# A change to a kernel

A Trainium2 kernel in raw Bass. Each change is traced through the code before it is run; then its result is given, and at the end why.

## The inputs

From the reference program:

~~~python
D_MODEL = 1024
BATCH = 1
SEQ = 1024
DEPTH = 1
DEC_BATCH = 8
DEC_SEQ = 1
PAST_LEN = 8192
PAGE_SIZE = 128
MIX_WIDTH = D_MODEL
HGRN_WIDTH = MIX_WIDTH // 2
HGRN_HEADS = 4
HGRN_DK = HGRN_WIDTH // HGRN_HEADS
HGRN_DV = HGRN_WIDTH // HGRN_HEADS
HGRN_CHUNK = 64
POOL_WIDTH = MIX_WIDTH - HGRN_WIDTH
POOL_WINDOWS = (2, 4, 8, 16)
POOL_GROUPS = len(POOL_WINDOWS)
POOL_GROUP_DIM = POOL_WIDTH // POOL_GROUPS
POOL_STATE = max(POOL_WINDOWS) - 1
IN_PROJ = 4 * HGRN_WIDTH + POOL_WIDTH
MEM_LEN = 256
X_HEADS = 4
X_HEAD_DIM = D_MODEL // X_HEADS
D_FF = -(-8 * D_MODEL // (3 * 256)) * 256
EPS = 1e-6
kernel_name = "hgrn2_pool_hybrid_decode_step"
_drawn_inputs = setup_inputs
def setup_inputs(seed: int = 0) -> dict:
    key = jax.random.key(seed)
    ks = jax.random.split(key, 24)
    f32 = jnp.float32
    nrm = lambda k, s, sc: jax.random.normal(k, s, f32) * sc
    gain = lambda k, s: 1.0 + 0.02 * jax.random.normal(k, s, f32)
    return {
        "x_prompt": nrm(ks[0], (BATCH, SEQ, D_MODEL), 1.0),
        "x_sample": nrm(ks[1], (DEC_BATCH, DEC_SEQ, D_MODEL), 1.0),
        "mem_prompt": nrm(ks[2], (BATCH, MEM_LEN, D_MODEL), 1.0),
        "state_hgrn": nrm(ks[3], (DEPTH, DEC_BATCH, HGRN_HEADS, HGRN_DK, HGRN_DV), 0.3),
        "state_pool": nrm(ks[4], (DEPTH, DEC_BATCH, POOL_STATE, POOL_WIDTH), 1.0),
        "cache_mem_k": nrm(ks[5], (DEPTH, DEC_BATCH, MEM_LEN, X_HEADS, X_HEAD_DIM), 1.0),
        "cache_mem_v": nrm(ks[6], (DEPTH, DEC_BATCH, MEM_LEN, X_HEADS, X_HEAD_DIM), 1.0),
        "g_mix": gain(ks[7], (DEPTH, D_MODEL)),
        "w_in": nrm(ks[8], (DEPTH, D_MODEL, IN_PROJ), D_MODEL ** -0.5),
        "hgrn_lb": nrm(ks[9], (DEPTH + 1, HGRN_WIDTH), 0.1),
        "hgrn_norm": gain(ks[10], (DEPTH, HGRN_WIDTH)),
        "pool_mix": nrm(ks[11], (DEPTH, POOL_GROUPS, POOL_GROUP_DIM, POOL_GROUP_DIM), POOL_GROUP_DIM ** -0.5),
        "pool_scale": gain(ks[12], (DEPTH, POOL_WIDTH)),
        "w_out": nrm(ks[13], (DEPTH, MIX_WIDTH, D_MODEL), MIX_WIDTH ** -0.5),
        "g_mem": gain(ks[14], (DEPTH, D_MODEL)),
        "w_mem_kv": nrm(ks[15], (DEPTH, D_MODEL, 2 * D_MODEL), D_MODEL ** -0.5),
        "g_cross": gain(ks[16], (DEPTH, D_MODEL)),
        "w_cq": nrm(ks[17], (DEPTH, D_MODEL, D_MODEL), D_MODEL ** -0.5),
        "w_co": nrm(ks[18], (DEPTH, D_MODEL, D_MODEL), D_MODEL ** -0.5),
        "g_ffn": gain(ks[19], (DEPTH, D_MODEL)),
        "w_ffn_in": nrm(ks[20], (DEPTH, D_MODEL, 2 * D_FF), D_MODEL ** -0.5),
        "w_ffn_out": nrm(ks[21], (DEPTH, D_FF, D_MODEL), D_FF ** -0.5),
        "g_final": gain(ks[22], (D_MODEL,)),
    }
def setup_inputs(seed=0):
    import zlib
    import numpy as np
    out = dict(_drawn_inputs(seed))
    spreads = {}
    factors = {'hgrn_norm': 8.0,
     'pool_scale': 5.286,
     'g_mem': 2.876,
     'g_cross': 8.0,
     'g_ffn': 4.561,
     'g_final': 2.816}
    for name, (base, spread) in spreads.items():
        noise = np.random.default_rng([zlib.crc32(name.encode()), seed]).standard_normal(out[name].shape)
        drawn = base * np.exp(spread * noise) if base else spread * noise
        out[name] = __import__('jax').numpy.asarray(drawn.astype(out[name].dtype))
    for name, factor in factors.items():
        out[name] = (out[name] * factor).astype(out[name].dtype)
    return out
~~~

## The kernel

This version passes the check below. Parts that the changes do not touch are left out, as marked.

~~~python
from contextlib import ExitStack
import numpy as np
import concourse.bass as bass
from concourse import mybir
from concourse.alu_op_type import AluOpType as ALU
ACT = mybir.ActivationFunctionType
F32 = mybir.dt.float32
F32R = mybir.dt.float32r
I32 = mybir.dt.int32
AX_X = mybir.AxisListType.X
P = 128
D = 1024
KB = D // P
TP = 1024
NS = 8
T = TP + NS
CH = 344
NC = T // CH
H = 4
W = 512
C = 64
MID = (C - 1) // 2
PAIRS = TP // (2 * C)
# ... lines 24 to 29 left out
GROUPS = ((0, 8), (8, 8), (16, 6))
# ... lines 31 to 36 left out
        self.name, self.stripes, self.chunks, self.gain = name, stripes, chunks, gain
        self.first = self.done = self.scaled = None
def make_phases():
    ph = [Phase("qfi", 12, NC, 0), Phase("gu", 8, NC, 0), Phase("out", 8, NC, None), Phase("cq", 8, NC, 1),
          Phase("kv", 16, 1, None), Phase("co", 8, NC, None)]
    for f0, fb in GROUPS:
        ph += [Phase(f"in{f0}", 2 * fb, NC, 2), Phase(f"down{f0}", 8, NC, None)]
    n, done, scaled = 0, 4, 0
    for p in ph:
        p.first, p.done, p.scaled = n, done, scaled
# ... lines 47 to 50 left out
def hybrid_layer(nc, t):
    t = {name: ap[0] if name in PER_LAYER else ap for name, ap in t.items()}
    phases = make_phases()
    ph = {p.name: p for p in phases}
    after = {a.name: b for a, b in zip(phases, phases[1:])}
    with ExitStack() as ctx:
# ... lines 57 to 67 left out
        x_hi = put("x_hi", [P, KB, T], F32R)
        x_lo = put("x_lo", [P, KB, T], F32R)
        raw = put("raw", [P, 2, KB, P])
        w_hi = [put(f"w_hi{s}", [P, KB, P], F32R) for s in range(2)]
        w_lo = [put(f"w_lo{s}", [P, KB, P], F32R) for s in range(2)]
        ident = put("ident", [P, P])
# ... lines 74 to 91 left out
        Z = T * 4
        proj = put("proj", [P, 20, T], at=r0)
        q_, f_, i_, g_, u_ = (proj[:, 4 * n:4 * n + 4, :] for n in range(5))
        y_lo = put("y_lo", [P, KB, T], F32R, at=r0)
        y_hi = put("y_hi", [P, KB, T], F32R, at=r0 + 8 * Z)
# ... lines 97 to 124 left out
        o_lo = put("o_lo", [P, KB, T], F32R, at=r0)
        o_hi = put("o_hi", [P, KB, T], F32R, at=r0 + 8 * Z)
# ... lines 127 to 150 left out
        so = put("so", [NS * H, D], at=r2)
# ... lines 152 to 154 left out
        s_lo = put("s_lo", [P, KB, T], F32R, at=r0)
        s_hi = put("s_hi", [P, KB, T], F32R, at=r0 + 8 * Z)
# ... lines 157 to 165 left out
        pm = ctx.enter_context(nc.psum_tensor("pm", [P, 8, 512], F32))
        bank = [pm[:, b, :] for b in range(8)]
# ... lines 168 to 171 left out
        hi_made = sem("hi_made")
        lo_made = sem("lo_made")
        mm_done = sem("mm_done")
        evac = sem("evac")
        const_in = sem("const_in")
        gmix_in = sem("gmix_in")
        setup = sem("setup")
# ... lines 179 to 181 left out
        x_split = sem("x_split")
# ... lines 183 to 185 left out
        rb_made = sem("rb_made")
# ... lines 187 to 232 left out
        yb_made = sem("yb_made")
        xsum = sem("xsum")
        xh_made = sem("xh_made")
        xl_made = sem("xl_made")
# ... lines 237 to 242 left out
        mem_step = sem("mem_step")
# ... lines 244 to 259 left out
        pv_out = sem("pv_out")
# ... lines 261 to 275 left out
        so_made = sem("so_made")
# ... lines 277 to 279 left out
        s_made = sem("s_made")
# ... lines 281 to 292 left out
        def stripe_src(p, j, s):
# ... lines 294 to 307 left out
            else:
                f0 = int(name[4:])
                fb = dict(GROUPS)[f0]
# ... lines 311 to 314 left out
        def _(sp):
            def load_stripe(p, i, s, wait=True):
# ... lines 317 to 319 left out
                kb = v.shape[1]
                src = v[:, :, bass.ds(i * step + (off + extra), P)]
                sp.dma_start(raw[:, s, 0:kb, :], src).then_inc(raw_in[s], 16)
            for n in range(9):
                src = t["x_prompt"][0, n * P:(n + 1) * P, :] if n < 8 else t["x_sample"].rearrange("b o d -> (b o) d")
# ... lines 325 to 343 left out
            for p in phases:
# ... lines 345 to 351 left out
                if p.name == "out":
                    sp.wait_ge(o_done, PAIRS + 2)
                    sp.wait_ge(S0_made, PAIRS + 1)
# ... lines 355 to 363 left out
                if p.name == "cq":
                    sp.wait_ge(mm_done, p.done)
# ... lines 366 to 375 left out
                if p.name == "kv":
                    k_rows = t["cache_mem_k"].rearrange("b m h d -> (b m) (h d)")
                    v_rows = t["cache_mem_v"].rearrange("b m h d -> (b m) (h d)")
                    sp.wait_ge(mem_step, 6)
# ... lines 380 to 412 left out
        def nxt(p, i, s, last):
            if s == 0:
                return p, i, 1
            if not last:
# ... lines 417 to 425 stand in the diff
        def _(pool):
            pool.memset(ident[:, :], 0.0).then_inc(setup, 1)
            pool.wait_ge(setup, 1)
            pool.affine_select(out=ident[:, :], in_=ident[:, :], compare_op=ALU.not_equal, fill=1.0, base=0,
                               pattern=[[-1, P]], channel_multiplier=1).then_inc(setup, 1)
            pool.memset(ones[:, :], 1.0).then_inc(setup, 1)
            pool.memset(cmaskf[:, :], 1.0).then_inc(setup, 1)
            pool.wait_ge(setup, 4)
            pool.affine_select(out=cmaskf[:, :], in_=cmaskf[:, :], compare_op=ALU.is_ge, fill=0.0, base=0,
                               pattern=[[1, P]], channel_multiplier=-1).then_inc(setup, 1)
            pool.wait_ge(setup, 5)
            pool.memset(cmaskf[0:C, C:P], 0.0).then_inc(setup, 1)
            pool.wait_ge(setup, 6)
            pool.tensor_copy(cmask[:, :], cmaskf[:, :]).then_inc(setup, 1)
            pool.memset(keep[:, :], 1.0).then_inc(setup, 1)
            pool.wait_ge(setup, 8)
            pool.memset(keep[:, :].rearrange("p (n c) -> p n c", c=C)[:, :, 0:1], 0.0).then_inc(setup, 1)
            pool.memset(eps[:, :], EPS).then_inc(setup, 1)
            pool.memset(pad[:, :], 0.0).then_inc(sq_made, 2)
            def gain_stripe(p, i, s):
                pool.wait_ge(raw_in[s], p.first * 8 + 16 * i + 16)
                g = gains[:, p.gain, :].unsqueeze(2).to_broadcast([P, KB, P])
                pool.tensor_tensor(raw[:, s, :, :], raw[:, s, :, :], g, ALU.mult).then_inc(gain_on, 1)
            def v_copy(i, s):
                p_ = 2 * i + s
                pool.wait_ge(evac, ph["gu"].done)
                pool.wait_ge(turned, p_ + 1)
                pool.tensor_copy(hg["iv"][:, :, :], i_[:, :, bass.ds(p_ * P, P)]).then_inc(iv_made, 1)
            def pooling():
# ... lines 455 to 459 left out
                pool.wait_ge(evac, ph["out"].done)
                pool.wait_ge(o_done, PAIRS + 2)
                pool.wait_ge(u_turned, 1)
                for g, w in enumerate(POOLW):
# ... lines 464 to 472 left out
                    pool.tensor_tensor(u_[:, g, 0:TP], cur, u_[:, g, 0:TP], ALU.subtract).then_inc(pooled, 1)
                    pool.wait_ge(pooled, g + 1)
            def final_squares():
                pool.wait_ge(s_made, 3 * FB)
                pool.memset(sqfin[:, :], 0.0).then_inc(fsq_added, 1)
                def body(i, last):
                    for s in range(2):
                        for c in range(NC):
                            e = 6 * i + 3 * s + c
                            a = acc[:, bass.ds(2 * i + s, 1), c * CH:(c + 1) * CH].squeeze(1)
                            pool.wait_ge(evac, p.done + e + 1)
                            pool.wait_ge(fsq_added, e + 1)
                            pool.tensor_tensor(fp[:, c % 2, :], a, a, ALU.mult).then_inc(fsq_made, 1)
                            pool.wait_ge(fsq_made, e + 1)
# ... lines 487 to 492 stand in the diff
                pool.wait_ge(smask_made, 1)
                for b in range(NS):
                    last = pool.memset(smask[:, b, b * H:(b + 1) * H], 1.0)
                last.then_inc(smask_made, 1)
                with pool.Fori(0, NS) as n:
# ... lines 498 to 502 left out
            def squares(p, i, s, c):
                e = 6 * i + 3 * s + c
                at = 0 if p.name == "out" else 8 * NC
                slot = (3 * s + c) % 2
                pool.wait_ge(xsum, at + e + 1)
                pool.wait_ge(setup, 10)
# ... lines 509 to 513 left out
            for p in phases:
                if p.name == "out":
                    pooling()
                if p.name in ("out", "co"):
                    pool.wait_ge(evac, p.done + 1)
                    pool.memset(sqacc[:, :], 0.0).then_inc(pool_zero, 1)
                    pool.wait_ge(pool_zero, 1 if p.name == "out" else 2)
                    def body(i, last):
                        if last:
                            gain_stripe(after[p.name], 0, 0)
                        for s in range(2):
                            for c in range(NC):
# ... lines 526 to 531 stand in the diff
                if p.gain is None:
                    continue
                if p is phases[0]:
                    pool.wait_ge(gmix_in, 16)
                ahead = p.name in ("cq", "in0")
                if ahead:
                    gain_stripe(p, 0, 1)
                with pool.Fori(1 if ahead else 0, p.stripes // 2) as i:
# ... lines 540 to 544 left out
        def _(act):
            def split_hi(p, i, s, free):
                act.wait_ge(raw_in[s], p.first * 8 + 16 * i + 16)
# ... lines 548 to 551 left out
                act.activation(w_hi[s][:, :, :], raw[:, s, :, :], ACT.Copy).then_inc(hi_made, 1)
            def split_next(p, i, s, last):
                n = nxt(p, i, s, last)
                if n:
                    split_hi(*n, free=p.done + 2 * p.chunks * i + s * p.chunks)
            split_hi(phases[0], 0, 0, None)
            act.wait_ge(chain, 1)
            act.wait_ge(setup, 10)
# ... lines 560 to 566 left out
            act.wait_ge(x_sq, 9)
            act.wait_ge(o_out, 1)
            act.preload_act_table_set(LN_EXP)
# ... lines 570 to 581 stand in the diff
                if i == 4:
                    act.wait_ge(evac, p.done + 24)
                    act.activation(f_, f_, ACT.Sigmoid, scale=-1.0).then_inc(k_act, 1)
# ... lines 585 to 623 left out
            def mixer_end():
                act.wait_ge(evac, ph["gu"].done + 4 * NC)
                act.activation(g_, g_, ACT.Sigmoid).then_inc(g_act, 1)
                act.wait_ge(past_turned, 1)
                act.wait_ge(o_done, PAIRS + 2)
# ... lines 629 to 655 left out
                for g in range(H):
                    for c in range(NC):
# ... lines 658 to 660 left out
                        act.activation(y_hi[:, 4 + g, c * CH:(c + 1) * CH], bank[3 + e % 3][:, 0:CH], ACT.Copy,
                                       scale=pscale[:, g:g + 1]).then_inc(yb_hi, 1)
            def norm_factors(n):
                act.preload_act_table_set(LN_EXP)
                act.wait_ge(sq_wide, n)
                r3_ = rb[:, :].rearrange("p (c n) -> p c n", c=NC)
                act.wait_ge(evac, ph["cq"].done if n == 1 else ph["in0"].done)
# ... lines 668 to 678 stand in the diff
                    if n:
                        act.wait_ge(mem_sq, n)
                    act.activation(mjunk[:, :], mtok[:, n, :], ACT.Square,
                                   accum_out=ss[:, 9 + n:10 + n]).then_inc(mem_sq, 1)
                act.wait_ge(mem_sq, 2)
                act.activation(rtok[:, 9:11], ss[:, 9:11], ACT.Ln, scale=1.0 / D, bias=eps[:, 0:1]).then_inc(mem_sq, 1)
                act.wait_ge(mem_sq, 3)
                act.activation(rtok[:, 9:11], rtok[:, 9:11], ACT.Exp, scale=-0.5).then_inc(mem_sq, 1)
            def q_block(n):
                if not isinstance(n, int) or n:
                    act.wait_ge(sc_done, n)
                act.wait_ge(evac, ph["kv"].done)
# ... lines 691 to 699 left out
            def sample_q(b):
                if not isinstance(b, int):
                    act.wait_ge(sq_w, b)
                act.wait_ge(evac, ph["kv"].done)
                act.activation(qcol[:, :].unsqueeze(2), qT[:, :, bass.ds(TP + b, 1)], ACT.Copy).then_inc(qc_made, 1)
            def keys_values(p):
                sample_q(0)
                def body(i, last):
                    split_next(p, i, 0, last)
                    if not last:
                        sample_q(i + 1)
                    split_next(p, i, 1, last)
                pairs(act, p, body)
            def attention():
# ... lines 714 to 716 left out
                def body(n, more):
                    if more:
                        q_block(n + 1)
                    act.wait_ge(pt_done, n + 1)
                    act.wait_ge(pv_done, n + 1)
                    act.activation(prT[:, :, :], wide(2).rearrange("p (k c) -> p k c", k=KB), ACT.Copy).then_inc(pt_out, 1)
                    if more:
                        exps(n + 1)
                with act.Fori(0, PAIRS - 1) as n:
                    body(n, True)
                body(PAIRS - 1, False)
# ... lines 728 to 730 left out
                               bias=sst[:, 1:2], accum_out=sst[:, 2:3]).then_inc(sex, 1)
            for p in phases[2:]:
# ... lines 733 to 742 stand in the diff
                    act.wait_ge(sv_done, 2 * NS + 1)
# ... lines 744 to 761 stand in the diff
            act.wait_ge(fsum, 1)
            for rows, cols in ((P, slice(0, 8)), (NS, slice(8, 9))):
# ... lines 764 to 771 left out
        def _(dve):
            dve.memset(ss[:, :], 1.0).then_inc(chain, 1)
            dve.memset(fac[:, 1:16], 0.0).then_inc(evac, 4)
            dve.memset(rtok[:, :], 0.0).then_inc(o_out, 1)
            dve.memset(fac[:, 0:1], 0.0).then_inc(pv_out, 1)
            def split_lo(n_):
                p, i, s = n_
                dve.wait_ge(hi_made, p.first + 2 * i + s + 1)
                dve.tensor_tensor(w_lo[s][:, :, :], raw[:, s, :, :], w_hi[s][:, :, :].bitcast(F32),
                                  ALU.subtract).then_inc(lo_made, 1)
            for n in range(9):
                cols = P if n < 8 else NS
                dve.wait_ge(x_turned, n + 1)
                src = wide(3 + 2 * (n % 2)).rearrange("p (k c) -> p k c", k=KB)[:, :, 0:cols]
                h_, l_ = x_hi[:, :, n * P:n * P + cols], x_lo[:, :, n * P:n * P + cols]
# ... lines 787 to 795 stand in the diff
            dve.tensor_tensor(lbt[:, :, :], lbt[:, :, :], lbw[:, 2:3, :].to_broadcast([P, 2, H]),
                              ALU.subtract).then_inc(chain, 1)
# ... lines 798 to 803 left out
            dve.wait_ge(rb_made, 1)
            def plain_evac(p, i, s, c, dst):
                dve.wait_ge(mm_done, p.done + 6 * i + 3 * s + c + 1)
                dve.tensor_tensor(dst, bank[c][:, 0:CH], rb[:, c * CH:(c + 1) * CH], ALU.mult).then_inc(evac, 1)
            def qfi_body(i, last):
                p = ph["qfi"]
                for s in range(2):
                    for c in range(NC):
# ... lines 812 to 820 stand in the diff
                n = 2 * i + s
                dve.wait_ge(lf_made, n + 1)
# ... lines 823 to 826 left out
                dve.tensor_tensor(flat(hg["lf"]).rearrange("p (n c) -> p n c", c=C),
                                  b4[:, :, C - 1:C].to_broadcast([P, 8, C]), b4, ALU.subtract).then_inc(e_made, 1)
                dve.tensor_tensor(flat(hg["d"]).rearrange("p (n c) -> p n c", c=C), b4,
                                  b4[:, :, MID:MID + 1].to_broadcast([P, 8, C]), ALU.subtract).then_inc(d_made, 1)
            def weigh(i, s):
                n = 2 * i + s
                qv, kv = q_[:, :, bass.ds(n * P, P)], f_[:, :, bass.ds(n * P, P)]
                e3 = hg["e3a" if s == 0 else "e3b"]
                dve.wait_ge(exp_e, n + 1)
                dve.tensor_tensor(hg["e4"][:, :, :], hg["e4"][:, :, :], kv, ALU.mult).then_inc(kn_made, 1)
# ... lines 837 to 840 left out
                dve.tensor_tensor(hg["e2"][:, :, :], hg["e2"][:, :, :], kv, ALU.mult).then_inc(qk_made, 1)
# ... lines 842 to 888 left out
            def mixer_end():
# ... lines 890 to 892 left out
                for b in range(NS):
                    so, sn, at_b = s_old[b % 2], s_new[b % 2], slice(TP + b, TP + b + 1)
# ... lines 895 to 905 left out
                    dve.tensor_tensor(sn[:, :, :], sn[:, :, :], so[:, :, :], ALU.add).then_inc(new_made, 1)
                dve.wait_ge(past_made, 1)
                dve.wait_ge(u_turned, 1)
                for g, w in enumerate(POOLW):
# ... lines 910 to 915 left out
                    dve.scalar_tensor_tensor(us, psums[:, g, :], 1.0 / w, us, ALU.mult, ALU.subtract).then_inc(spooled, 1)
# ... lines 917 to 920 left out
                for h in range(H):
# ... lines 922 to 927 left out
                    dve.tensor_copy(y_hi[:, h, :], o).then_inc(y_step, 1)
                    dve.wait_ge(y_step, 3 * h + 3)
                    dve.tensor_tensor(y_lo[:, h, :], o, y_hi[:, h, :].bitcast(F32), ALU.subtract).then_inc(ya_made, 1)
                for g in range(H):
                    for c in range(NC):
                        e = 3 * g + c
                        dve.wait_ge(yb_hi, e + 1)
                        dve.scalar_tensor_tensor(y_lo[:, 4 + g, c * CH:(c + 1) * CH], bank[3 + e % 3][:, 0:CH],
                                                 pscale[:, g:g + 1], y_hi[:, 4 + g, c * CH:(c + 1) * CH].bitcast(F32),
                                                 ALU.mult, ALU.subtract).then_inc(yb_made, 1)
            def residual(p):
                at = 0 if p.name == "out" else 8 * NC
                def body(i, last):
                    for s in range(2):
                        for c in range(NC):
                            e = 6 * i + 3 * s + c
                            xn = xnew[:, (3 * s + c) % 2, :]
                            xh = x_hi[:, bass.ds(2 * i + s, 1), c * CH:(c + 1) * CH].squeeze(1)
                            xl = x_lo[:, bass.ds(2 * i + s, 1), c * CH:(c + 1) * CH].squeeze(1)
                            dve.wait_ge(sq_made, at + e + 1)
                            dve.wait_ge(mm_done, p.done + e + 1)
                            dve.tensor_tensor(xn, bank[c][:, 0:CH], xh.bitcast(F32), ALU.add).then_inc(evac, 1)
                            dve.wait_ge(evac, p.done + e + 1)
                            dve.tensor_tensor(xn, xn, xl.bitcast(F32), ALU.add).then_inc(xsum, 1)
                            dve.wait_ge(xsum, at + e + 1)
                            dve.tensor_scalar(xh, xn, 1.0, None, ALU.mult).then_inc(xh_made, 1)
                            dve.wait_ge(xh_made, at + e + 1)
                            dve.tensor_tensor(xl, xn, xh.bitcast(F32), ALU.subtract).then_inc(xl_made, 1)
                            if c == 0:
                                n = nxt(p, i, s, last)
                                if n:
# ... lines 959 to 964 stand in the diff
                        for c in range(NC):
# ... lines 966 to 974 stand in the diff
                        dve.wait_ge(mem_step, 3)
                    dve.tensor_tensor(mf[:, :, :], wide(3 + 2 * n).rearrange("p (k c) -> p k c", k=KB),
                                      gmem[:, :].unsqueeze(2).to_broadcast([P, KB, P]), ALU.mult).then_inc(mem_step, 1)
                    dve.wait_ge(mem_step, 3 * n + 1)
                    mh, ml = m_hi[:, :, n * P:(n + 1) * P], m_lo[:, :, n * P:(n + 1) * P]
                    dve.tensor_copy(mh, mf[:, :, :]).then_inc(mem_step, 1)
                    dve.wait_ge(mem_step, 3 * n + 2)
                    dve.tensor_tensor(ml, mf[:, :, :], mh.bitcast(F32), ALU.subtract).then_inc(mem_step, 1)
# ... lines 983 to 985 left out
            def keys_values(p):
                def sample_scores(i, s):
# ... lines 988 to 990 left out
                    dve.wait_ge(setup, 10)
# ... lines 992 to 995 left out
                    last.then_inc(ssx_made, 1)
                    dve.wait_ge(ssx_made, 2 * i + s + 1)
# ... lines 998 to 1006 stand in the diff
                                          ALU.mult).then_inc(evac, 1)
                pairs(dve, p, body)
# ... lines 1009 to 1020 left out
            def attention():
# ... lines 1022 to 1033 left out
                def outputs_(n):
                    dve.wait_ge(pv_done, n + 2)
                    src = wide(4).rearrange("p (k c) -> p k c", k=KB)
                    oh = o_hi[:, :, bass.ds(n * P, P)]
                    dve.tensor_scalar(oh, src, 1.0, None, ALU.mult).then_inc(pv_hi, 1)
                    dve.wait_ge(pv_hi, n + 1)
                    dve.tensor_tensor(o_lo[:, :, bass.ds(n * P, P)], src, oh.bitcast(F32), ALU.subtract).then_inc(pv_out, 1)
# ... lines 1041 to 1045 left out
                with dve.Fori(0, PAIRS - 1) as n:
                    maxima(n + 1)
                    normalize(n + 1)
# ... lines 1049 to 1055 stand in the diff
                dve.wait_ge(so_made, 1)
                for h in range(H):
                    last = dve.tensor_tensor(o_lo[:, 2 * h:2 * h + 2, TP:T], src[:, 2 * h:2 * h + 2, :, h],
                                             o_hi[:, 2 * h:2 * h + 2, TP:T].bitcast(F32), ALU.subtract)
# ... lines 1060 to 1069 stand in the diff
                        n = 3 * (f0 + i) + c + 1
                        dve.wait_ge(evac, p.done + 6 * i + 3 + c + 1)
                        dve.wait_ge(silu_made, n)
                        dve.tensor_tensor(fp[:, c % 2, :], fp[:, c % 2, :], fa[:, c * CH:(c + 1) * CH],
                                          ALU.mult).then_inc(fprod, 1)
                        sh = s_hi[:, bass.ds(i, 1), c * CH:(c + 1) * CH].squeeze(1)
                        sl = s_lo[:, bass.ds(i, 1), c * CH:(c + 1) * CH].squeeze(1)
                        dve.wait_ge(fprod, n)
                        dve.tensor_scalar(sh, fp[:, c % 2, :], 1.0, None, ALU.mult).then_inc(s_hi_made, 1)
                        dve.wait_ge(s_hi_made, n)
# ... lines 1080 to 1086 stand in the diff
                    dve.wait_ge(acc_made, 8 * NC)
                    dve.wait_ge(evac, p.done)
                def body(i, last):
                    for s in range(2):
                        for c in range(NC):
                            e = 6 * i + 3 * s + c
                            at_ = (bass.ds(2 * i + s, 1), slice(c * CH, (c + 1) * CH))
                            a = acc[:, at_[0], at_[1]].squeeze(1)
                            dve.wait_ge(mm_done, p.done + e + 1)
                            add = x_hi[:, at_[0], at_[1]].squeeze(1).bitcast(F32) if first else a
                            dve.tensor_tensor(a, bank[c][:, 0:CH], add, ALU.add).then_inc(evac, 1)
                            if first:
                                dve.wait_ge(evac, p.done + e + 1)
                                dve.tensor_tensor(a, a, x_lo[:, at_[0], at_[1]].squeeze(1).bitcast(F32),
                                                  ALU.add).then_inc(acc_made, 1)
                            if c == 0:
                                n = nxt(p, i, s, last)
                                if n:
                                    split_lo(n)
                pairs(dve, p, body)
            for p in phases[2:]:
# ... lines 1108 to 1111 left out
                    queries(p)
                elif p.name == "kv":
                    keys_values(p)
# ... lines 1115 to 1121 stand in the diff
                    ffn_down(p)
            dve.wait_ge(gfin_in, 16)
            dve.wait_ge(yfac, 2)
# ... lines 1125 to 1132 left out
        def _(pe):
# ... lines 1134 to 1141 left out
            def chunk(p, i, s, c, hi, lo, kb=KB):
                if c == 0:
                    pe.wait_ge(lo_made, p.first + 2 * i + s + 1)
                pe.wait_ge(evac, p.done + 6 * i + 3 * s - 2 + c)
                stripe_chunk(p, i, s, c, hi, lo, kb)
            pe.wait_ge(setup, 10)
            for n in range(9):
                rows = P if n < 8 else NS
                pe.wait_ge(x_in[n], 16)
                if n >= 2:
                    pe.wait_ge(x_split, 2 * (n - 1))
                for k in range(KB):
                    last = pe.transpose(wide(3 + 2 * (n % 2))[:, k * P:k * P + rows],
                                        xt[n][0:rows, k * P:(k + 1) * P], ident[0:rows, 0:rows])
# ... lines 1156 to 1161 stand in the diff
                cols = P if n < 8 else NS
# ... lines 1163 to 1169 stand in the diff
            def turn(i, s):
                n = 2 * i + s
                pe.wait_ge(kn_made, n + 1)
                pe.wait_ge(iv_made, n + 1)
                pe.wait_ge(o_out, n + 1)
                for h in range(H):
                    pe.transpose(bank[3][:, h * P:(h + 1) * P], hg["e4"][:, h, :], ident[:, :])
                for h in range(H):
                    last = pe.transpose(bank[4][:, h * P:(h + 1) * P], hg["iv"][:, h, :], ident[:, :])
# ... lines 1179 to 1212 left out
            def mixer_end():
                pe.wait_ge(evac, ph["gu"].done + 8 * NC)
                pe.wait_ge(o_out, PAIRS + 1)
# ... lines 1216 to 1219 left out
                pe.wait_ge(masked, PAIRS + 1)
# ... lines 1221 to 1224 left out
                pe.wait_ge(S0_made, PAIRS + 1)
# ... lines 1226 to 1253 left out
                for g in range(H):
                    pe.wait_ge(pooled, g + 1)
                    for c in range(NC):
                        e = 3 * g + c
                        if e >= 3:
                            pe.wait_ge(yb_made, e - 2)
# ... lines 1260 to 1274 stand in the diff
            def memory_in():
                pe.wait_ge(mem_in, 32)
                pe.wait_ge(rb_made, 3)
                for n in range(2):
                    for k in range(KB):
                        last = pe.transpose(wide(3 + 2 * n)[:, k * P:(k + 1) * P], mtok[:, n, k * P:(k + 1) * P], ident[:, :])
                    last.then_inc(mem_turned, 1)
                pe.wait_ge(mem_sq, 4)
                for n in range(2):
# ... lines 1284 to 1291 stand in the diff
                    pe.wait_ge(ssc_made, 2 * i + 1)
                    for k in range(KB):
                        last = pe.matmul(wide(2)[:, k * P:(k + 1) * P], qcol[:, k:k + 1].to_broadcast([P, P]),
                                         ident[:, :], start=True, stop=True)
                    last.then_inc(sq_w, 1)
                    for s in range(2):
                        pe.wait_ge(lo_made, p.first + 2 * i + s + 1)
                        pe.wait_ge(evac, p.done + 2 * i + s - 1)
                        stripe_chunk(p, i, s, 0, m_hi, m_lo, cols=M, out=bank[s][:, 0:M])
                pe.wait_ge(evac, ph["co"].done)
# ... lines 1302 to 1313 left out
            def attention():
# ... lines 1315 to 1330 left out
                def values(n):
                    pe.wait_ge(pt_out, n + 1)
                    pe.wait_ge(pv_out, n + 1)
# ... lines 1334 to 1359 left out
                with pe.Fori(0, PAIRS - 1) as n:
# ... lines 1361 to 1364 left out
                turn_p(PAIRS - 1)
                sample_values(NS - 1, True)
# ... lines 1367 to 1397 stand in the diff
                if n >= 3:
                    pe.wait_ge(y_made, n - 2)
                for k in range(KB):
                    last = pe.transpose(wide(Y_BANKS[n % 3])[0:rows, k * P:(k + 1) * P],
                                        acc[:, k, n * P:n * P + rows], ident[:, :])
# ... lines 1403 to 1405 left out
            pe.wait_ge(fsq_added, 8 * NC + 1)
# ... lines 1407 to 1435 left out
~~~

## The check

Each version is built for the chip and then run in the instruction-level simulator with its race detector on. The run must end, and the outputs must be finite and agree with the reference within bounds. A version can fail by a data race, a semaphore race, a deadlock, NaN or inf, wrong values, a read of memory that it has not written, or a refusal by the build. The simulator fills memory that was never written with NaN and refuses most reads of bytes that still belong to an earlier tile.

## Change 1, to the kernel above

~~~diff
--- before.py
+++ after.py
@@ -417,9 +417,11 @@
                 return p, i + 1, 0
             q = after.get(p.name)
             return (q, 0, 0) if q else None
-        def pairs(eng, p, body):
+        def pairs(eng, p, body, peel=False):
             n = p.stripes // 2
-            with eng.Fori(0, n - 1) as i:
+            if peel:
+                body(0, False)
+            with eng.Fori(1 if peel else 0, n - 1) as i:
                 body(i, False)
             body(n - 1, True)
         @block.gpsimd
@@ -487,6 +489,17 @@
                             cc = sqfin[:, c * CH:(c + 1) * CH]
                             pool.tensor_tensor(cc, cc, fp[:, c % 2, :], ALU.add).then_inc(fsq_added, 1)
                 pairs(pool, p, body)
+            def split_kv():
+                def body(i, last):
+                    for s in range(2):
+                        n = nxt(p, i, s, last)
+                        count = n[0].first + 2 * n[1] + n[2]
+                        pool.wait_ge(lo_made, count)
+                        pool.wait_ge(hi_made, count + 1)
+                        pool.wait_ge(setup, 10)
+                        pool.tensor_tensor(w_lo[n[2]][:, :, :], raw[:, n[2], :, :], w_hi[n[2]][:, :, :].bitcast(F32),
+                                           ALU.subtract).then_inc(lo_made, 1)
+                pairs(pool, p, body)
             def sample_values():
                 pool.wait_ge(evac, p.done)
                 pool.memset(smask[:, :, :], 0.0).then_inc(smask_made, 1)
@@ -526,6 +539,7 @@
                                 squares(p, i, s, c)
                     pairs(pool, p, body)
                 if p.name == "kv":
+                    split_kv()
                     sample_values()
                 if p is phases[-1]:
                     final_squares()
@@ -570,12 +584,14 @@
             act.activation(rtok[:, 0:9], ss[:, 0:9], ACT.Ln, scale=1.0 / D, bias=eps[:, 0:1]).then_inc(x_sq, 1)
             act.wait_ge(x_sq, 10)
             act.activation(rtok[:, 0:9], rtok[:, 0:9], ACT.Exp, scale=-0.5).then_inc(r_made, 1)
+            split_next(ph["qfi"], 0, 0, False)
             act.wait_ge(chain, 3)
             act.activation(lbw[:, 0:2, :], lbt[:, :, :], ACT.Exp).then_inc(r_made, 1)
             p = ph["qfi"]
             for i in range(6):
                 for s in range(2):
-                    split_next(p, i, s, i == 5)
+                    if (i, s) != (0, 0):
+                        split_next(p, i, s, i == 5)
                 if i == 2:
                     act.wait_ge(evac, p.done + 12)
                     act.activation(q_, q_, ACT.Silu).then_inc(q_act, 1)
@@ -668,11 +684,13 @@
                 act.activation(r3_, pm[:, 3:6, 0:CH], ACT.Ln, scale=1.0 / D, bias=eps[:, 0:1]).then_inc(rb_made, 1)
                 act.wait_ge(rb_made, 2 * n)
                 act.activation(r3_, r3_, ACT.Exp, scale=-0.5).then_inc(rb_made, 1)
-            def split_only(p):
+            def split_only(p, between=None):
                 def body(i, last):
                     for s in range(2):
                         split_next(p, i, s, last)
-                pairs(act, p, body)
+                        if between and type(i) is int and i == 0 and s == 0:
+                            between()
+                pairs(act, p, body, peel=between is not None)
             def memory_in():
                 for n in range(2):
                     act.wait_ge(mem_in, 32)
@@ -733,10 +751,8 @@
                 if p.name == "out":
                     mixer_end()
                     split_only(p)
-                    norm_factors(1)
                 elif p.name == "cq":
-                    split_only(p)
-                    memory_in()
+                    split_only(p, lambda: (norm_factors(1), memory_in()))
                 elif p.name == "kv":
                     keys_values(p)
                     attention()
@@ -744,18 +760,19 @@
                     act.activation(so[:, :], wide(6)[0:NS * H, :], ACT.Copy).then_inc(so_out, 1)
                 elif p.name == "co":
                     split_only(p)
-                    norm_factors(2)
                 elif p.name.startswith("in"):
                     g0 = int(p.name[2:])
                     def body(i, last):
                         split_next(p, i, 0, last)
+                        if p.name == "in0" and type(i) is int and i == 0:
+                            norm_factors(2)
                         for c in range(NC):
                             act.wait_ge(evac, p.done + 6 * i + c + 1)
                             cc = fa[:, c * CH:(c + 1) * CH]
                             act.activation(cc, cc, ACT.Silu).then_inc(silu_made, 1)
                             if c == 1:
                                 split_next(p, i, 1, last)
-                    pairs(act, p, body)
+                    pairs(act, p, body, peel=p.name == "in0")
                 else:
                     split_only(p)
             act.preload_act_table_set(LN_EXP)
@@ -787,9 +804,11 @@
                 dve.tensor_copy(h_, src).then_inc(x_split, 1)
                 dve.wait_ge(x_split, 2 * n + 1)
                 dve.tensor_tensor(l_, src, h_.bitcast(F32), ALU.subtract).then_inc(x_split, 1)
-            split_lo((phases[0], 0, 0))
+                if n == 3:
+                    split_lo((phases[0], 0, 0))
             dve.wait_ge(r_wide, 1)
             dve.tensor_copy(rb[:, :], wide(5, 3)[:, 0:T]).then_inc(rb_made, 1)
+            split_lo((phases[0], 0, 1))
             dve.wait_ge(const_in, 16 * 6)
             dve.tensor_tensor(lbw[:, 2, :], lbt[:, 0, :], lbt[:, 1, :], ALU.max).then_inc(chain, 1)
             dve.wait_ge(chain, 2)
@@ -812,9 +831,9 @@
                         plain_evac(p, i, s, c, proj[:, bass.ds(2 * i + s, 1), c * CH:(c + 1) * CH].squeeze(1))
                         if c == 0:
                             n = nxt(p, i, s, last)
-                            if n:
+                            if n and not (type(i) is int and i == 0 and s == 0):
                                 split_lo(n)
-            pairs(dve, ph["qfi"], qfi_body)
+            pairs(dve, ph["qfi"], qfi_body, peel=True)
             def flat(x):
                 return x[:, :, :].rearrange("p h c -> p (h c)")
             def decays(i, s):
@@ -959,6 +978,7 @@
                                     split_lo(n)
                 pairs(dve, p, body)
             def queries(p):
+                split_lo((p, 0, 1))
                 dve.wait_ge(rb_made, 3)
                 def body(i, last):
                     for s in range(2):
@@ -966,9 +986,12 @@
                             plain_evac(p, i, s, c, qT[:, bass.ds(2 * i + s, 1), c * CH:(c + 1) * CH].squeeze(1))
                             if c == 0:
                                 n = nxt(p, i, s, last)
-                                if n:
+                                if n and not (type(i) is int and i == 0 and s == 0):
                                     split_lo(n)
-                pairs(dve, p, body)
+                    if type(i) is int and i == 0:
+                        memory_in()
+                pairs(dve, p, body, peel=True)
+            def memory_in():
                 for n in range(2):
                     dve.wait_ge(mem_turned, n + 1)
                     if n:
@@ -998,9 +1021,6 @@
                     dve.tensor_scalar(ssc[:, s, bass.ds(i * H, H)], ssx[:, s, :], 1.0, None, ALU.mult).then_inc(ssc_made, 1)
                 def body(i, last):
                     for s in range(2):
-                        n = nxt(p, i, s, last)
-                        if n:
-                            split_lo(n)
                         sample_scores(i, s)
                         dve.wait_ge(mm_done, p.done + 2 * i + s + 1)
                         dve.tensor_tensor(kvT[:, bass.ds(2 * i + s, 1), :].squeeze(1), bank[s][:, 0:M], rbm[:, :],
@@ -1049,7 +1069,7 @@
                     outputs_(n)
                 outputs_(PAIRS - 1)
                 dve.wait_ge(so_turned, 1)
-                src = bank[0][:, 0:256].rearrange("p (k b h) -> p k b h", k=KB, h=H)
+                src = bank[7][:, 0:256].rearrange("p (k b h) -> p k b h", k=KB, h=H)
                 for h in range(H):
                     last = dve.tensor_copy(o_hi[:, 2 * h:2 * h + 2, TP:T], src[:, 2 * h:2 * h + 2, :, h])
                 last.then_inc(so_made, 1)
@@ -1060,10 +1080,14 @@
                 last.then_inc(so_made, 1)
             def ffn_in(p):
                 f0 = int(p.name[2:])
+                ahead = p.name == "in0"
+                if ahead:
+                    split_lo((p, 0, 1))
+                    dve.wait_ge(rb_made, 5)
                 def body(i, last):
                     for c in range(NC):
                         plain_evac(p, i, 0, c, fa[:, c * CH:(c + 1) * CH])
-                        if c == 0:
+                        if c == 0 and not (ahead and type(i) is int and i == 0):
                             split_lo(nxt(p, i, 0, last))
                     for c in range(NC):
                         plain_evac(p, i, 1, c, fp[:, c % 2, :])
@@ -1080,7 +1104,7 @@
                         dve.tensor_tensor(sl, fp[:, c % 2, :], sh.bitcast(F32), ALU.subtract).then_inc(s_made, 1)
                         if c == 0:
                             split_lo(nxt(p, i, 1, last))
-                pairs(dve, p, body)
+                pairs(dve, p, body, peel=ahead)
             def ffn_down(p):
                 first = p.name == "down0"
                 if not first:
@@ -1115,7 +1139,6 @@
                     attention()
                 elif p.name == "co":
                     residual(p)
-                    dve.wait_ge(rb_made, 5)
                 elif p.name.startswith("in"):
                     ffn_in(p)
                 else:
@@ -1156,6 +1179,10 @@
                     if n == 0 and k < 6:
                         last.then_inc((mm_done, turned, ap_done, o_done, pv_done, ssc_made)[k], (4, 1, 1, 2, 1, 1)[k])
                 last.then_inc(x_turned, 1)
+                if n in (5, 8):
+                    c = (n - 5) // 3
+                    pe.wait_ge(x_split, 2 * (3 + 3 * c))
+                    chunk(ph["qfi"], 0, 0, c, x_hi, x_lo)
             pe.wait_ge(x_split, 18)
             pe.wait_ge(r_made, 1)
             for n in range(9):
@@ -1163,7 +1190,10 @@
                 last = pe.matmul(wide(5, 3)[:, n * P:n * P + cols], rtok[:, n:n + 1].to_broadcast([P, P]),
                                  ident[:, 0:cols], start=True, stop=True)
             last.then_inc(r_wide, 1)
-            with pe.Fori(0, 6) as i:
+            chunk(ph["qfi"], 0, 0, 2, x_hi, x_lo)
+            for c in range(NC):
+                chunk(ph["qfi"], 0, 1, c, x_hi, x_lo)
+            with pe.Fori(1, 6) as i:
                 for s in range(2):
                     for c in range(NC):
                         chunk(ph["qfi"], i, s, c, x_hi, x_lo)
@@ -1260,15 +1290,26 @@
                         pe.matmul(bank[3 + e % 3][:, 0:CH], pmix[:, g, :], u_[:, g, c * CH:(c + 1) * CH],
                                   start=True, stop=True).then_inc(mixed, 1)
                 pe.wait_ge(ya_made, H)
-                pe.wait_ge(yb_made, 3 * H)
             def norm_sums(n):
+                def before(c):
+                    pe.wait_ge(xl_made, 8 * NC * n - 2 + c)
+                    if c == 2:
+                        sums(n)
+                return before
+            def sums(n):
                 pe.wait_ge(sq_added, 8 * NC * n)
                 for c in range(NC):
                     last = pe.matmul(bank[3 + c][:, 0:CH], ones[:, :], sqacc[:, c * CH:(c + 1) * CH], start=True, stop=True)
                 last.then_inc(sq_wide, 1)
-                pe.wait_ge(xl_made, 8 * NC * n)
-            def product(p, hi, lo, kb=KB):
-                with pe.Fori(0, p.stripes // 2) as i:
+            def product(p, hi, lo, before, kb=KB, behind=None):
+                for s in range(2):
+                    for c in range(NC):
+                        if s == 0 and before:
+                            before(c)
+                        chunk(p, 0, s, c, hi, lo, kb)
+                if behind:
+                    behind()
+                with pe.Fori(1, p.stripes // 2) as i:
                     for s in range(2):
                         for c in range(NC):
                             chunk(p, i, s, c, hi, lo, kb)
@@ -1284,8 +1325,6 @@
                     last = pe.matmul(bank[7][:, n * P:(n + 1) * P], rtok[:, 9 + n:10 + n].to_broadcast([P, P]),
                                      ident[:, :], start=True, stop=True)
                 last.then_inc(rbm_wide, 1)
-                pe.wait_ge(mem_step, 6)
-                pe.wait_ge(evac, ph["kv"].done)
             def keys_values(p):
                 with pe.Fori(0, p.stripes // 2) as i:
                     pe.wait_ge(qc_made, i + 1)
@@ -1367,31 +1406,27 @@
                 values(PAIRS - 1)
                 pe.wait_ge(so_out, 1)
                 for k in range(KB):
-                    last = pe.transpose(bank[0][:, k * 32:(k + 1) * 32], so[:, k * P:(k + 1) * P], ident[0:32, 0:32])
+                    last = pe.transpose(bank[7][:, k * 32:(k + 1) * 32], so[:, k * P:(k + 1) * P], ident[0:32, 0:32])
                 last.then_inc(so_turned, 1)
-                pe.wait_ge(so_made, 2)
             for p in phases[2:]:
                 if p.name == "out":
                     mixer_end()
-                    product(p, y_hi, y_lo)
+                    product(p, y_hi, y_lo, lambda c: pe.wait_ge(yb_made, 3 * H - 2 + c))
                 elif p.name == "cq":
-                    norm_sums(1)
-                    product(p, x_hi, x_lo)
+                    product(p, x_hi, x_lo, norm_sums(1), behind=memory_in)
                 elif p.name == "kv":
-                    memory_in()
+                    pe.wait_ge(mem_step, 6)
                     keys_values(p)
                     attention()
                 elif p.name == "co":
-                    product(p, o_hi, o_lo)
+                    product(p, o_hi, o_lo,
+                            lambda c: pe.wait_ge(so_made, 2) if c == 2 else pe.wait_ge(pv_out, PAIRS + 1))
                 elif p.name.startswith("in"):
-                    if p.name == "in0":
-                        norm_sums(2)
-                    product(p, x_hi, x_lo)
+                    product(p, x_hi, x_lo, norm_sums(2) if p.name == "in0" else None)
                 else:
                     f0 = int(p.name[4:])
                     fb = dict(GROUPS)[f0]
-                    pe.wait_ge(s_made, 3 * (f0 + fb))
-                    product(p, s_hi, s_lo, fb)
+                    product(p, s_hi, s_lo, lambda c: pe.wait_ge(s_made, 3 * (f0 + fb) - 2 + c), fb)
             pe.wait_ge(evac, phases[-1].done + 8 * NC)
             def turn_y(n):
                 rows = P if n < 8 else NS
~~~

### Trace

1. Hunks in order.
- `pairs` gains `peel`, which runs trip 0 with the int 0.
- Pool gains `split_kv` (`lo_made`, `hi_made`, `w_lo`, `raw`), called before `sample_values`.
- ACT: the split of (qfi,0,1) moves up; `norm_factors(1)` and `memory_in` move into cq pair 0; `norm_factors(2)` moves into in0 pair 0.
- DVE: the splits of (qfi,0,0), (qfi,0,1), (cq,0,1) and (in0,0,1) move up; `memory_in` follows cq pair 0; kv splits are removed; the `so` readback uses bank 7; `rb_made` 5 moves into `ffn_in`.
- PE: early qfi chunks at n=5 and n=8; `product` peels pair 0 with `before(c)` and `behind`; `so` transposes go to bank 7; several whole-phase waits become per-chunk waits.

2. Early qfi chunks. After n=5, `pe.wait_ge(x_split, 6)` covers tiles 0..2, columns 0..383; chunk 0 needs 0..343. After n=8, 12 covers columns 0..767; chunk 1 needs up to 687. Chunk 2 follows `x_split` 18. The `evac` waits are 2, 3, 4, and the `fac` memset gave 4. Banks 0..2 are disjoint from the transposes' wide(3) and wide(5) (banks 3..6) and from the norm matmuls in 5..7. `lo_made` 1 comes after DVE tile 3, which needs `x_turned` 4, already issued. Does DVE's wait for `hi_made` 1 close a cycle? ACT's `split_hi(phases[0], 0, 0, None)` precedes its waits on x, and the pool gain needs only `gmix_in` and `raw_in`. No cycle appears.

3. Stripe (0,1). DVE copies `rb`, then waits `hi_made` 2. ACT makes it right after `r_made` 1 and before `chain` 3; DVE's `chain` increments follow. PE's chunk (0,1,0) waits `evac` 5, which DVE gives after `rb_made` 1. DVE trip 0 skips only s=0, and s=1 splits (1,0); ACT skips only (0,0). Each stripe is split exactly once.

4. out product. y column chunk c is complete at e=9+c, so `yb_made` 10+c; `3 * H - 2 + c` gives 10, 11, 12. `ya_made` H stays for the other half. Pool mixing banks are 3..5 and chunks use 0..2, so DVE may still be reading 4 and 5 while bank 0 is written.

5. cq start on PE. `xl_made` 22, 23, 24 match last-stripe e=21, 22, 23. `evac` waits cq.done-2+c mean that bank c has been read for its last out result. At c=2, `sums(1)` waits `sq_added` 24 and writes banks 3..5 after `yb_made` 12 was seen. ACT has split (cq,0,1) before `between`, then `sq_wide` 1 lets it write `rb`, giving `rb_made` 3. DVE splits (cq,0,1) first, then waits `rb_made` 3. PE's chunk (0,1,0) needs `lo_made` first+2 and `evac` cq.done+1; both arrive. ACT's next split, (1,0), comes after `memory_in`, which waits only for `mem_in` and its own `mem_sq`. DVE's split of (1,0) therefore waits without holding anything ACT needs.

6. `mem_in` is now needed in cq pair 0. SP's load stands behind `sp.wait_ge(mm_done, p.done)`, the count at the end of out, reached before this. Whether cq's remaining stripe loads come earlier in SP's queue is left out. If they did, `mem_in` would wait on later stripes; the printed wait on cq's starting count would then be superfluous, which points the other way but does not decide it.

7. PE's `behind`. wide(3) and wide(5) cover banks 3..6, and `rb_made` 3 shows that ACT has finished reading 3..5. Bank 7 then takes the factors after `mem_sq` 4. DVE's `memory_in` runs after body(0) and has already split (1,0), so PE goes on. The name is bound before `queries` is called. `mem_step` 6 now arrives early in cq and can release SP's key loads sooner; their buffer is not shown. `qT` must survive to kv, so it cannot be that buffer's partner, and x is kept.

8. kv on PE. Dropped `evac` kv.done: `qc_made` comes from ACT's `sample_q`, which waits `evac` kv.done, so bank 2 is free before wide(2). Bank 3 is closed by `mem_step` 6. Bank 0 needs kv.done-2 and the wait is kv.done-1.

9. `split_kv`. DVE's cq tail splits (kv,0,0), making `lo_made` kv.first+1. Pool's first trip has count = kv.first+1 and waits `hi_made` kv.first+2, then increments. A middle trip i=3: counts first+7 and first+8. The last trip, i=7, ends with (co,0,0), count co.first. Do two engines' increments of `lo_made` race? Pool waits DVE's count before its first. DVE's next, (co,0,1), follows `mm_done` co.done+1, which PE reaches only after `lo_made` co.first+1 from Pool. They are chained. `w_lo` is free because, as the old DVE path required, `hi_made` follows ACT's freeing wait; that line is left out but has the same arguments. All operands are SBUF, legal for this engine; the Trainium skill's PSUM page bars GpSimd only from PSUM. `sample_values` starts later; PE's matching work is in `attention`, after all kv stripes.

10. Attention end. ACT copies `wide(6)[0:NS * H, :]` from banks 6 and 7, then `so_out`; PE waits it before transposing into bank 7. DVE reads bank 7 while PE may write banks 0 and 1 for co: separate banks, so the collision rule of the Trainium skill's PSUM page is not met. `pv_out` starts at 1 and gains 8: 9 = PAIRS+1, covering prompt columns 0..1023. Chunks 0 and 1 end at 687; chunk 2 holds columns 1024..1031 and waits `so_made` 2. Its prompt part is covered by the earlier `pv_out`.

11. in0. `xl_made` 46, 47, 48; `sums(2)` at `sq_added` 48. ACT splits (in0,0,1) and then runs `norm_factors(2)`; DVE takes the split, then `rb_made` 5. Its s=0 skip matches, and (1,0) is split after `silu_made` 1; ACT makes that stripe after silu c=1, whose `evac` came in DVE's first loop. No cycle.

12. down. `s_made` 3*(f0+fb)-2+c names the last stripe's chunk c; for in0, 22, 23, 24. `evac` done-2+c frees bank c. `fb` lands in `kb` positionally.

13. Nothing printed leads to a failure. The riskiest new access is Pool's `w_lo` write with a shared `lo_made`, closed by `pool.wait_ge(lo_made, count)` and `pool.wait_ge(hi_made, count + 1)`. The remaining doubt is the unprinted SP order and the buffer overlays under the earlier memory stage. The forecast is a pass.

Verdict before the run: it passes the check (chance of passing: 77 in 100).

### Result

The version passed the check.

## Why change 1 passed

A near version failed with a data race:

~~~text
PsumBankConflict: PSUM bank conflict (core 0): PE WRITE(pm) and the earlier DVE READ(pm) both use PSUM bank 0, partitions 0-31, and nothing orders them: the earlier instruction is DVE instruction #693 and engine PE is only synchronized with DVE instructions through #689.
Prior Instruction I-3188 : DVE TensorCopy out=[dt.float32r@o_hi_111_set+7216:[[8256, 128], [1032, 2], [1, 8]]] in=[dt.float32@pm_set+195:[[4096, 128], [4, 16]]]  update:S[so_made]++1
[cut]
~~~

From that version to this one (the hunks that bear on the fault; 9 others are left out):

~~~diff
--- before.py
+++ after.py
@@ -1057,5 +1070,5 @@
                 outputs_(PAIRS - 1)
                 dve.wait_ge(so_turned, 1)
-                src = bank[0][:, 0:256].rearrange("p (k b h) -> p k b h", k=KB, h=H)
+                src = bank[7][:, 0:256].rearrange("p (k b h) -> p k b h", k=KB, h=H)
                 for h in range(H):
                     last = dve.tensor_copy(o_hi[:, 2 * h:2 * h + 2, TP:T], src[:, 2 * h:2 * h + 2, :, h])
@@ -1387,5 +1407,5 @@
                 pe.wait_ge(so_out, 1)
                 for k in range(KB):
-                    last = pe.transpose(bank[0][:, k * 32:(k + 1) * 32], so[:, k * P:(k + 1) * P], ident[0:32, 0:32])
+                    last = pe.transpose(bank[7][:, k * 32:(k + 1) * 32], so[:, k * P:(k + 1) * P], ident[0:32, 0:32])
                 last.then_inc(so_turned, 1)
             for p in phases[2:]:
~~~

The weakest place is the end of attention. PE transposes `so` into a bank, DVE reads it back, and `co` starts at once. The passing kernel had `pe.wait_ge(so_made, 2)` after the transposes, so no `co` chunk could start before DVE's readback ended. The change removes that wait and asks it only for the third chunk: `lambda c: pe.wait_ge(so_made, 2) if c == 2 else pe.wait_ge(pv_out, PAIRS + 1)`. Chunk 0 writes bank 0 after `pv_out` 9, which DVE raises before it reads `so`.

The near version still used bank 0 for the transposes and the readback. Its message names a DVE TensorCopy reading `pm` at 195, that is 6*32+3: the h=3 copy that raises `so_made`. PE was synchronized only through #689, likely the last `pv_out` write; the conflicting PE write is likely `co` chunk 0, though the message does not name it.

Here both lines use `bank[7]`, while chunks 0 and 1 write banks 0 and 1. PE passes `so_made` 2 before chunk 2, so its later writes to any bank follow the readback. ACT's read of bank 7 through `wide(6)` is closed by `so_out`. The deciding rule, that a PE write and a DVE read of one bank and quadrant must be ordered, is in the message and on the Trainium skill's PSUM page.

On a chip. No chip run of this version is shown, and a pass in the simulator leaves that open.

The trace in hindsight. The forecast was right. Step 10 decided it: it set DVE's bank 7 read against `co` writes in banks 0 and 1, and recounted `pv_out` as 1+8 = 9. It did not add that chunk 2's `so_made` wait also orders later bank 7 writers. Step 13 called the Pool write of `w_lo` the riskiest access; the near version's failure points to the bank choice of step 10. Step 6 (SP's order), step 7 (the key buffer) and step 9 (the line freeing `w_lo`) rested on lines left out or a guess; the pass settles those doubts for the simulated run.

To carry over. When a wait that held a whole phase is moved to a later chunk, list every access that the old wait ordered, PSUM readbacks included, and check that the chunks now released write other banks or quadrants and read none of the SBUF columns that those accesses write, or are still ordered after those accesses.
